# A change to a kernel

A Trainium2 kernel in raw Bass. Each change is traced through the code before it is run; then its result is given, and at the end why.

## The inputs

From the reference program:

~~~python
D_MODEL = 1024
BATCH = 1
SEQ = 256
DEPTH = 1
GLA_HEADS = 4
GLA_DK = D_MODEL // 16
GLA_DV = D_MODEL // 8
GLA_LOWRANK = 16
GLA_TAU = 16.0
GLA_CHUNK = 64
MOBA_HEADS = 4
MOBA_DH = 128
MOBA_BLOCK = 256
MOBA_TOPK = 3
MOBA_QCHUNK = 32
NUM_BUCKETS = 32
MAX_DISTANCE = 128
MAX_EXACT = NUM_BUCKETS // 2
D_FF = 2816
FFN_RES = 0.5
EPS = 1e-6
N_MOD = 9
GLA_QK_W = GLA_HEADS * GLA_DK
GLA_V_W = GLA_HEADS * GLA_DV
MOBA_W = MOBA_HEADS * MOBA_DH
IN_SIZES = (GLA_QK_W, GLA_QK_W, GLA_V_W, GLA_LOWRANK, GLA_V_W, MOBA_W, MOBA_W, MOBA_W, D_MODEL, D_MODEL)
IN_WIDTH = sum(IN_SIZES)
DEPTH_2 = 2
HEAD_DIM = 64
CONV_CH = 256
CONV_WIDTH = 3
HGRN_HEADS = 4
HGRN_DK = 64
HGRN_DV = 64
HGRN_QK = HGRN_HEADS * HGRN_DK
HGRN_WIDTH = HGRN_HEADS * HGRN_DV
CHUNK = 64
FOX_HEADS = 8
FOX_WIDTH = FOX_HEADS * HEAD_DIM
Q_BLOCK = 128
MIX_WIDTH = CONV_CH + HGRN_WIDTH + FOX_WIDTH
MIX_IN = sum(MIX_IN_SIZES)
MASK_VALUE = -1e30
_drawn_inputs = setup_inputs
def setup_inputs(seed=0):
    out = dict(first_inputs(seed))
    for name, value in second_inputs(seed + 1).items():
        if name != "x":
            out[name + "_2"] = value
    return out
def setup_inputs(seed=0):
    import zlib
    import numpy as np
    out = dict(_drawn_inputs(seed))
    spreads = {}
    factors = {'b_ada': 4.005,
     'norm_ff1': 4.383,
     'norm_mix': 2.799,
     'b_gla_lr': 5.848,
     'gla_norm': 6.442,
     'norm_ff2': 4.536,
     'ffn1_norm_2': 3.597,
     'hgrn_out_gain_2': 8.0,
     'fox_q_gain_2': 8.0,
     'fox_k_gain_2': 8.0,
     'ffn2_norm_2': 5.39}
    for name, (base, spread) in spreads.items():
        noise = np.random.default_rng([zlib.crc32(name.encode()), seed]).standard_normal(out[name].shape)
        drawn = base * np.exp(spread * noise) if base else spread * noise
        out[name] = __import__('jax').numpy.asarray(drawn.astype(out[name].dtype))
    for name, factor in factors.items():
        out[name] = (out[name] * factor).astype(out[name].dtype)
    return out
~~~

## The kernel

This version passes the check below. Parts that the changes do not touch are left out, as marked.

~~~python
from contextlib import ExitStack
import concourse.bass as bass
from concourse import mybir
import numpy as np
F32 = mybir.dt.float32
F32R = mybir.dt.float32r
U8 = mybir.dt.uint8
ALU = mybir.AluOpType
ACT = mybir.ActivationFunctionType
AX_X = mybir.AxisListType.X
P = 128
T = 256
TT = T // P
D = 1024
KD = D // P
F = 2816
KF = F // P
RING = 4
SLOT = 2048
HI_LEAD = 3
LO_LEAD = 2
NMOD = 9
ADA = NMOD * KD
GROUPS = NMOD - 2
PIECE = D
DIRECT = 3
EPS = 1e-6
NEG = -1e30
LEVELS = [128, 64, 32, 16, 8, 4, 2, 1, 0]
MAX_EXACT, NUM_BUCKETS, MAX_DISTANCE = 16, 32, 128
LIN_FIRST = [3, 2, 2]
TAU = 16.0
GLA_CHUNKS = [("lq", 0, "f"), ("lk", 256, "f"), ("lv0", 512, "t"), ("lv1", 768, "t"),
# ... lines 34 to 36 left out
MIX_CHUNKS = [("g8", 1024, "f"), ("lq", 768, "f"), ("aq0", 1792, "f"), ("aq1", 2048, "f"),
              ("ak0", 2304, "f"), ("ak1", 2560, "f"), ("av0", 2816, "t"), ("g4", 0, "f"), ("av1", 3072, "t"),
              ("g6", 512, "f"), ("g12", 256, "f"), ("lv0", 1280, "t"), ("g0", 1536, "f")]
GLR_AT, GLR_N = 1024, 16
FF_AT, FF_N = 3328, 8
IN_CHUNKS = [GLA_CHUNKS, MIX_CHUNKS, MIX_CHUNKS]
ATT_HEADS = [4, 8, 8]
ATT_DH = [128, 64, 64]
ATT_FIRST = [10, 7, 7]
LIN_DV = [128, 64, 64]
Q_AT, K_AT = 4, 6
LIN_AT = [0, 2, 2]
def chunk_columns():
    cols, first = [], {}
    def add(name, counts):
        first[name] = len(cols)
        cols.extend(counts)
    def ffn(i):
        add(f"up{i}", [SLOT] * KF)
        add(f"down{i}", [KF // 2 * P] * (2 * KD))
# ... lines 57 to 67 left out
def att_slot(m, s, side):
    if m == 0:
        return s - ATT_FIRST[m] if side else None
    return 2 * (s - ATT_FIRST[m]) + side - 1
STEPS = [len(chunks) for chunks in IN_CHUNKS]
LIN_OUT = [13, 12, 12]
PAIRS = [[0, 1, 2, 3], [2, 3, 0, 1], [2, 3, 0, 1]]
COLS, FIRST = chunk_columns()
UNIT = {}
def count_units():
    n = 0
    names = sorted(FIRST, key=FIRST.get)
    for name in names:
        UNIT[name] = n
        n += {"up": KF, "do": KD, "br": KD, "ou": 4}.get(name[:2], 0)
        if name[:2] == "in":
            n += len(IN_CHUNKS[int(name[2:])])
count_units()
STATS = ["up0", "in0", "up1", "in1", "up3", "up4", "in2", "up5"]
FOLLOWS = {"down1": "up2", "down2": "in1", "out1": "up3", "down3": "up4", "down4": "in2", "out2": "up5"}
SPLITS = ["up0", "in0", "branch", "out0", "up1", "up2", "in1", "out1", "up3", "up4", "in2", "out2", "up5"]
C_IDENT, C_ANTI, C_HEAD, C_CAUSAL = 0, 128, 256, 384
C_N = 512
# ... lines 91 to 107 left out
    key, query = i[:, None], i[None, :]
# ... lines 109 to 114 left out
def build(nc, a, out):
    with ExitStack() as ctx:
        ctx.enter_context(nc.allow_non_contiguous_dma(reason="two vectors of a few elements"))
        def sb(name, shape, dt=F32):
            return ctx.enter_context(nc.sbuf_tensor(name, shape, dt))
        def sem(name):
            return ctx.enter_context(nc.semaphore(name))
        raw = sb("raw", [P, RING, SLOT])
        early = ExitStack()
        ada_early = early.enter_context(nc.sbuf_tensor("ada_early", [P, KD, 2 * D], F32))
# ... lines 125 to 137 left out
        mix_lo = place_of_in_turn.enter_context(nc.sbuf_tensor("mix_lo", [P, KD, T], F32R))
# ... lines 139 to 155 left out
        negc_parts = place_of_sq.enter_context(nc.sbuf_tensor("negc_parts", [P, T], F32R))
# ... lines 157 to 172 left out
        scratch = nc.dram_tensor("bias_by_distance", [4, 384], F32)
        intra = sb("intra", [P, 8, P])
        level_mask = sb("level_mask", [P, len(LEVELS) - 1, P], U8)
# ... lines 176 to 180 left out
        hhi = hidden.enter_context(nc.sbuf_tensor("hhi", [P, KF, T], F32R))
        hlo = hidden.enter_context(nc.sbuf_tensor("hlo", [P, KF, T], F32R))
# ... lines 183 to 185 left out
        mix_hi = place_of_aq_ak.enter_context(nc.sbuf_tensor("mix_hi", [P, KD, T], F32R))
# ... lines 187 to 191 left out
        lq, lk = gat[:, 16:18], gat[:, 18:20]
        mask_in = gat[:].rearrange("p a t -> p (a t)")[:, 0:(len(LEVELS) - 1) * P]
        early_sum = gat[:, 4:12].rearrange("p a t -> p (a t)")
        piece_sums = [intra[:].rearrange("p a c -> p (a c)")] * 5 + [gat[:, 12:16].rearrange("p a t -> p (a t)")] * 2
        bcum = sb("bcum", [P, 2, T])
        xqk = sb("xqk", [P, 2, 2, T])
# ... lines 198 to 202 left out
        psum = [ctx.enter_context(nc.psum_tensor(f"bank{i}", [P, 512], F32)) for i in range(4)]
        wide = ctx.enter_context(nc.psum_tensor("wide", [P, 1024], F32))
        ps_score = ctx.enter_context(nc.psum_tensor("ps_score", [P, 512], F32))
        ps_turn = ctx.enter_context(nc.psum_tensor("ps_turn", [P, 512], F32))
# ... lines 207 to 211 left out
        causal = const[:, C_CAUSAL:C_CAUSAL + P]
        def pick(hd):
            return pick_parts[:, hd:hd + 1].to_broadcast([P, P])
        landed = [sem(f"landed{i}") for i in range(RING)]
        hi_ready = sem("hi_ready")
# ... lines 217 to 274 left out
        A_GLAN, A_BGL, A_HG, A_FQ, A_FK = 112, 113, 115, 117, 119
        B_FF1, B_MIX, B_FF2, B_LB, B_CONV = 0, 16, 32, 48, 52
        A_ROWS, B_ROWS = 121, 64
        def rows(ap):
            return ap.rearrange("l (k c) -> (l k) c", c=P)
# ... lines 280 to 286 left out
        for at, name in ((A_HG, "hgrn_out_gain_2"), (A_FQ, "fox_q_gain_2"), (A_FK, "fox_k_gain_2")):
# ... lines 288 to 301 left out
        later_loads += [(prob[0:NUM_BUCKETS, :], a["by_distance"][0:NUM_BUCKETS]),
                        (prob_t[0:4, :], a["by_distance"][NUM_BUCKETS:])]
        w2 = a["ffn1_w_in_2"], a["ffn2_w_in_2"]
        ffn_w = [(a["w_ff1_gate"][0], a["w_ff1_up"][0], a["w_ff1_down"][0]),
                 (a["w_ff2_gate"][0], a["w_ff2_up"][0], a["w_ff2_down"][0])]
        for layer in range(2):
            for n in range(2):
                w = w2[n][layer]
                ffn_w.append((w[:, 0:F], w[:, F:2 * F], a[f"ffn{n + 1}_w_out_2"][layer]))
        in_w = [a["w_in"][0], a["w_mix_in_2"][0], a["w_mix_in_2"][1]]
        out_w = [a["w_out"][0], a["w_mix_out_2"][0], a["w_mix_out_2"][1]]
        def norm_gain(name):
            if name in ("up0", "in0", "up1"):
                j = ("up0", "in0", "up1").index(name)
                return gain[:, j], mod[:, 3 * j * KD:(3 * j + 1) * KD]
            at = {"up2": B_FF1, "in1": B_MIX, "up3": B_FF2, "up4": B_FF1 + 8, "in2": B_MIX + 8, "up5": B_FF2 + 8}[name]
            return vec_b[:, at:at + 8], zero8
        def next_gain(name):
            if name == "down1":
                return gain_f[:]
            return norm_gain(FOLLOWS[name])[0] if name in FOLLOWS else None
        def tiles_of(tile, m, it=0, per=0):
            if isinstance(it, int):
                return tile[:, m]
            return tile[:, bass.ds(it * per + m, 1)].rearrange("p a t -> p (a t)")
        def column(tile, m, it=0, per=0):
            return tile[:, m:m + 1] if isinstance(it, int) else tile[:, bass.ds(it * per + m, 1)]
        def residual_gate(i):
            return [half[:, 0:8], half[:, 8:16]][i] if i < 2 else half8
        def seg(name):
            return FIRST[name], UNIT[name]
        def kview(tile, slot, k, width):
            return tile[:, slot, 0:k * width].rearrange("p (k c) -> p k c", k=k)
        def score_bank(m, t):
            return ps_mod if m and t % 2 else ps_score
        def up_turns(eng, i, step, after_first=None):
            wide_ = 2 if i == 0 else 1
            turns = (KF - HI_LEAD) // RING
            if after_first:
                for t in range(RING):
                    step(t)
                    if t == 0:
                        after_first()
            with eng.Fori(1 if after_first else 0, turns, wide_) as it:
                for t in range(wide_ * RING):
                    step(t, it)
            for t in range(turns * RING, KF):
                step(t)
        class Chain:
            def __init__(self, eng, done):
                self.eng, self.done, self.n = eng, done, 0
            def __call__(self, ins):
                self.n += 1
                ins.then_inc(self.done, 1)
                self.eng.wait_ge(self.done, self.n)
        block = ctx.enter_context(nc.Block())
        @block.sync
        def _(sp):
            def load(n, parts, it=0):
                sp.wait_ge(lo_ready, it * RING + n + 1)
                for dst, src in parts:
                    sp.dma_start(dst, src).then_inc(landed[n % RING], 16)
            def up_parts(i, n, t, it=0):
                wg, wu, _ = ffn_w[i]
                v = kview(raw, n % RING, KD, 2 * P)
                return [(v[:, :, j * P:(j + 1) * P],
                         w[:, bass.ds(it * RING * P + t * P, P)].rearrange("(k p) c -> p k c", p=P))
                        for j, w in enumerate((wg, wu))]
            def down_parts(i, n, d, it=0):
                wd = ffn_w[i][2]
                v = kview(raw, n % RING, KF // 2, P)
                src = wd[(d % 2) * (F // 2):(d % 2 + 1) * (F // 2), bass.ds(it * 2 * P + d // 2 * P, P)]
                src = src.rearrange("(k p) c -> p k c", p=P)
                return [(v[:, 0:6], src[:, 0:6]), (v[:, 6:11], src[:, 6:11])]
# ... lines 376 to 389 left out
            def plain(w, n, at):
                v = kview(raw, n % RING, KD, 256)
                src = w[:, at:at + 256].rearrange("(k p) c -> p k c", p=P)
                return [(v[:, 4 * j:4 * j + 4], src[:, 4 * j:4 * j + 4]) for j in range(2)]
# ... lines 394 to 411 left out
            for k in range(KD):
                if k == KD - 2:
                    load(0, up_parts(0, 0, 0))
                parts = [slice(0, 2 * D)] if k < KD - 1 else [slice(0, D), slice(D, 2 * D)]
                for j, c in enumerate(parts):
                    sp.dma_start(ada_early[:, k, c], a["w_ada"][0, k * P:(k + 1) * P, c]
# ... lines 418 to 423 left out
            for layer in (1, 2):
                ffn(2 * layer)
                mixer(layer)
                ffn(2 * layer + 1)
            for tt in range(TT):
                sp.wait_ge(out_taken, 2 * (tt + 1))
                sp.dma_start(out[0, tt * P:(tt + 1) * P], u[:].rearrange("p k t -> p (k t)")[:, tt * D:(tt + 1) * D]
                             ).then_inc(stored, 16)
            sp.wait_ge(stored, 16 * TT)
        @block.gpsimd
        def _(pool):
            link = Chain(pool, pool_done)
            norms = [0]
            def ada_load(j, it=0):
                if j >= 2:
                    pool.wait_ge(ada_step, it * RING + j - 1)
                k, at = j % KD, (2 + j // KD) * D
                src = a["w_ada"][0, k * P:(k + 1) * P, at:at + D] if isinstance(it, int) else \
                    a["w_ada"][0, k * P:(k + 1) * P, bass.ds(it * (RING * D // KD) + at, D)]
                pool.dma_start(ada_raw[:, j % 2], src).then_inc(ada_landed[j % 2], 16)
            def square_tile(k, first, last):
                if first:
                    link(nc.gpsimd.tensor_tensor(sumsq[:], h[:, k], h[:, k], ALU.mult))
                    return
                link(nc.gpsimd.tensor_tensor(sq[:], h[:, k], h[:, k], ALU.mult))
                ins = nc.gpsimd.tensor_tensor(sumsq[:], sumsq[:], sq[:], ALU.add)
                if last:
                    ins.then_inc(summed, 1)
                    norms[0] += 1
                else:
                    link(ins)
            def sum_of_squares(ready, at, tiles, extra=None):
                if norms[0]:
                    pool.wait_ge(stat, norms[0])
                for k in range(KD):
                    if extra:
                        extra(k)
                    if k % tiles == 0:
                        pool.wait_ge(ready, at + k // tiles + 1)
                    square_tile(k, k == 0, k == KD - 1)
            def sums_over_units(name, tiles, extra=None):
                sum_of_squares(evacuated, 2 + UNIT[name], tiles, extra)
            def final_squares(k):
                pool.wait_ge(evacuated, 2 + UNIT["down1"] + k + 1)
                dst = sumsq_f if k == 0 else sq
                link(nc.gpsimd.tensor_scalar(sq[:], h[:, k], vec_a[:, A_FIN + k:A_FIN + k + 1], 1.0, ALU.mult, ALU.mult))
                link(nc.gpsimd.tensor_tensor(dst[:], sq[:], sq[:], ALU.mult))
                if k:
                    link(nc.gpsimd.tensor_tensor(sumsq_f, sumsq_f, sq[:], ALU.add))
            def halves(tile, s):
                v = tile.rearrange("p a (n b s) -> p (a n) b s", b=2, s=s)
                return v[:, :, 0], v[:, :, 1]
            def level_diffs(m, l):
                s = LEVELS[l]
                bl, br = halves(bcum[:], s)
                dl, dr = halves(dec[:, l % 2], s)
                if l == 0:
                    pool.wait_ge(bcum_ready, m + 1)
                elif l >= 2:
                    pool.wait_ge(xqk_ready, m * (len(LEVELS) - 1) + l - 1)
                if s == P:
                    nc.gpsimd.tensor_copy(dr, br)
# ... lines 486 to 492 left out
            def level_scale(m, l):
                s = LEVELS[l]
                dl, dr = halves(dec[:, l % 2], s)
                xl, xr = halves(xqk[:, l % 2], s)
                pool.wait_ge(decays, m * (len(LEVELS) - 1) + l + 1)
                if m and l == 0:
                    pool.wait_ge(lk_ready, 2 * m)
                if l >= 2:
                    pool.wait_ge(level_ready, m * len(LEVELS) + l - 1)
                nc.gpsimd.tensor_tensor(xl, halves(lk, s)[0], dl, ALU.mult)
                nc.gpsimd.tensor_tensor(xr, halves(lq, s)[1], dr, ALU.mult).then_inc(xqk_ready, 1)
            def conv(m):
                x_, c_, b_, y, tmp = gat[:, 4:6], gat[:, 6:8], gat[:, 12:14], u[:, 0:2], gat[:, 10:12]
                pool.wait_ge(evacuated, 2 + UNIT[f"in{m}"] + [name for name, _, _ in MIX_CHUNKS].index("g12") + 1)
                link(nc.gpsimd.tensor_tensor(x_, x_, c_, ALU.mult))
                def tap(w, hp):
                    at = B_CONV + 6 * (m - 1) + 2 * w + hp
                    return vec_b[:, at:at + 1]
# ... lines 511 to 517 left out
            def mixer(m):
                if m:
                    nc.gpsimd.memset(in_turn[:], 0.0).then_inc(qz_clear, 1)
                for s in range(STEPS[m]):
                    if m == 0 and s == 2:
                        pool.wait_ge(mod_ready, 2 * (4 + 3))
                        nc.gpsimd.memset(intra[:], 0.0).then_inc(intra_clear, 1)
                    if m == 0 and s < KD - 1:
                        ada_load(5 * KD + 2 + 2 * s)
# ... lines 527 to 534 left out
            def affine(name, dst):
                g, b = norm_gain(name)
                i = STATS.index(name)
                for kk in range(4):
                    pool.wait_ge(scaled, 4 * i + kk + 1)
                    for k in (2 * kk, 2 * kk + 1):
                        ins = nc.gpsimd.tensor_scalar(dst[:, k], dst[:, k], g[:, k:k + 1], b[:, k:k + 1],
                                                      ALU.mult, ALU.add)
                    ins.then_inc(u_ready, 1)
# ... lines 544 to 575 left out
            def split_hi(n, it=0):
                cols = COLS[n]
                act.wait_ge(landed[n % RING], it * 32 + 32 * (n // RING + 1))
                act.wait_ge(chunk_used, it * RING + n + 1)
                nc.scalar.copy(whi[:, n % RING, 0:cols], raw[:, n % RING, 0:cols]).then_inc(hi_ready, 1)
            def split_ahead(n, it=0):
                if n + HI_LEAD < len(COLS):
                    split_hi(n + HI_LEAD, it)
            def split_u(name, ready, at):
                for kk in range(4):
                    act.wait_ge(ready, at + kk + 1)
                    nc.scalar.copy(uhi[:, 2 * kk:2 * kk + 2], u[:, 2 * kk:2 * kk + 2]).then_inc(uhi_ready, 2)
            def root_of_mean(name):
                i = STATS.index(name)
                act.wait_ge(stat, i + 1 + (i > 2))
                w = T if i < 3 else T + TT
                nc.scalar.activation(rstd[:, 0:w], ps_stat[:, 0:w], ACT.Sqrt, bias=eps[:], scale=1.0 / D).then_inc(rms, 1)
            def norm(name):
                root_of_mean(name)
                split_u(name, u_ready, 4 * STATS.index(name))
            def gained_hi(g, e, k, it=0, per=0, per_e=0):
                act.wait_ge(evacuated, it * per_e + 2 + e + 1)
                nc.scalar.activation(tiles_of(uhi, k, it, per), tiles_of(h, k, it, per), ACT.Identity,
                                     scale=column(g, k, it, per)).then_inc(uhi_ready, 1)
            def final_norms():
                act.wait_ge(stat_f, 1)
                act.wait_ge(mean_f, 1)
                nc.scalar.activation(rstd[:, 0:T], sumsq_f, ACT.Sqrt, scale=1.0 / D).then_inc(rms_f, 1)
                nc.scalar.activation(rstd_f, ps_stat[:, 0:T], ACT.Sqrt, bias=eps[:], scale=1.0 / D).then_inc(rms_f, 1)
# ... lines 605 to 625 left out
                def down(t, it=0):
                    split_ahead(n0 + t, it)
                    if t % 2 and g is not None:
                        gained_hi(g, e0 + t // 2, t // 2, it, 2, 2)
# ... lines 630 to 634 left out
            def att_exp(m, t):
                if t is None or not 0 <= t < ATT_HEADS[m]:
                    return
                c = sum(ATT_HEADS[:m]) + t + 1
                act.wait_ge(max_ready, c)
                if c > 1:
                    act.wait_ge(prob_turned, c - 1)
                for j, (lo, hi) in enumerate(((0, P), (P, 3 * P))):
                    nc.scalar.activation(prob[:, lo:hi], score_bank(m, t)[:, lo:hi], ACT.Exp,
                                         bias=st_max[:, t % 2, 2 + j:3 + j],
                                         accum_out=st_max[:, t % 2, 4 + j:5 + j]).then_inc(exp_ready, 1)
            def lin_root(m, xs, w):
                act.wait_ge(lin_stat, m + 1)
                link(nc.scalar.activation(xs, wide[:, 0:w * T].rearrange("p (k t) -> p k t", t=T), ACT.Ln, bias=eps[:],
                                          scale=1.0 / LIN_DV[m]))
                nc.scalar.activation(xs, xs, ACT.Exp, scale=-0.5).then_inc(lin_rms, 1)
            def split_mixed_hi(m, pairs=range(4)):
                for kk in pairs:
                    if m and kk == 0:
                        act.wait_ge(conv_ready, m)
                    elif kk < 2:
                        act.wait_ge(lin_mixed, m + 1)
                    else:
                        act.wait_ge(att_taken, sum(ATT_HEADS[:m + 1]))
                    nc.scalar.copy(mix_hi[:, 2 * kk:2 * kk + 2], u[:, 2 * kk:2 * kk + 2]).then_inc(uhi_ready, 2)
# ... lines 660 to 774 left out
        def _(dve):
            link = Chain(dve, dve_done)
            def split_lo(n, it=0):
                cols = COLS[n]
                dve.wait_ge(hi_ready, it * RING + n + 1)
                nc.vector.tensor_tensor(wlo[:, n % RING, 0:cols], raw[:, n % RING, 0:cols],
                                        whi[:, n % RING, 0:cols].bitcast(F32), ALU.subtract).then_inc(lo_ready, 1)
            def split_lo_half(n, side):
                if n >= len(COLS):
                    return
                c = slice(side * COLS[n] // 2, (side + 1) * COLS[n] // 2)
                dve.wait_ge(hi_ready, n + 1)
                ins = nc.vector.tensor_tensor(wlo[:, n % RING, c], raw[:, n % RING, c], whi[:, n % RING, c].bitcast(F32),
                                              ALU.subtract)
                if side:
                    ins.then_inc(lo_ready, 1)
            def split_ahead(n, it=0):
                if n + LO_LEAD < len(COLS):
                    split_lo(n + LO_LEAD, it)
            def split_u(name):
                q = SPLITS.index(name)
                for kk in range(4):
                    s = slice(2 * kk, 2 * kk + 2)
                    dve.wait_ge(uhi_ready, KD * q + 2 * kk + 2)
                    nc.vector.tensor_tensor(ulo[:, s], u[:, s], uhi[:, s].bitcast(F32), ALU.subtract
                                            ).then_inc(ulo_ready, 2)
            def gained_lo(q, g, k, it=0, per=0):
                dve.wait_ge(uhi_ready, it * per + KD * q + k + 1)
                nc.vector.scalar_tensor_tensor(out=tiles_of(ulo, k, it, per), in0=tiles_of(h, k, it, per),
                                               scalar=column(g, k, it, per),
                                               in1=tiles_of(uhi, k, it, per).bitcast(F32),
                                               op0=ALU.mult, op1=ALU.subtract).then_inc(ulo_ready, 1)
            def scale_u(name):
                dve.wait_ge(rms, STATS.index(name) + 1)
                link(nc.vector.reciprocal(rstd[:, 0:T], rstd[:, 0:T]))
                for kk in range(4):
                    s = slice(2 * kk, 2 * kk + 2)
                    nc.vector.tensor_tensor(u[:, s], h[:, s], by_token(2), ALU.mult).then_inc(scaled, 1)
            def norm(name):
                scale_u(name)
                split_u(name)
            def by_token(n):
                return rstd[:, 0:T].unsqueeze(1).to_broadcast([P, n, T])
            def scale_of(name):
                dve.wait_ge(rms, STATS.index(name) + 1)
                link(nc.vector.reciprocal(rstd[:], rstd[:]))
            def final_norms():
                dve.wait_ge(stat_f, 1)
                link(nc.vector.tensor_scalar(sq_f, ps_stat[:, 0:T], EPS, EPS * EPS * D, ALU.mult, ALU.add))
                nc.vector.tensor_tensor(sumsq_f, ps_stat[:, T:2 * T], sq_f, ALU.add).then_inc(mean_f, 1)
                dve.wait_ge(rms_f, 1)
                link(nc.vector.reciprocal(rstd[:, 0:T], rstd[:, 0:T]))
            def final_residual():
                dve.wait_ge(rms_f, 2)
                link(nc.vector.reciprocal(rstd_f, rstd_f))
                for k in range(KD):
                    ins = nc.vector.scalar_tensor_tensor(out=h[:, k], in0=h[:, k], scalar=vec_a[:, A_FIN + k:A_FIN + k + 1],
                                                         in1=rstd_f, op0=ALU.mult, op1=ALU.mult)
                link(ins)
            def early_sum_step(k, half_=None):
                c = slice(0, 2 * D) if half_ is None else slice(half_ * D, (half_ + 1) * D)
                dve.wait_ge(early_landed[k + (half_ or 0)], 16)
                if k == DIRECT:
                    ins = nc.vector.tensor_scalar(early_sum[:, c], ada_early[:, k, c], c_act[:, k:k + 1], None, ALU.mult)
                else:
                    dve.wait_ge(early_step, k - DIRECT)
                    ins = nc.vector.scalar_tensor_tensor(out=early_sum[:, c], in0=ada_early[:, k, c],
                                                         scalar=c_act[:, k:k + 1], in1=early_sum[:, c],
                                                         op0=ALU.mult, op1=ALU.add)
                ins.then_inc(early_step, 1)
# ... lines 845 to 857 left out
            def group_take(g, it=0):
                lo = (2 + g) * KD
                if isinstance(it, int):
                    dst, bias = mod[:, lo:lo + KD], vec_a[:, A_ADA + lo:A_ADA + lo + KD]
                else:
                    dst = mod[:, bass.ds(it * RING + lo, KD)]
                    bias = vec_a[:, bass.ds(it * RING + A_ADA + lo, KD)]
                dve.wait_ge(mod_ready, it + 2 * (g + 3))
                nc.vector.tensor_tensor(dst, ps_mod[:, 0:KD], bias, ALU.add).then_inc(mod_taken, 1)
            def gain_make(j, at):
                link(nc.vector.tensor_scalar(gain[:, j], mod[:, (3 * j + 1) * KD:(3 * j + 2) * KD], 1.0, None, ALU.add))
                nc.vector.tensor_tensor(gain[:, j], gain[:, j], vec_a[:, at:at + 8], ALU.mult).then_inc(mods, 1)
# ... lines 870 to 925 left out
            def log_gates(m):
                z, l_, la, t_ = gat[:, 8:10], gat[:, 6:8], gat[:, 10:12], gat[:, 4:6]
                dve.wait_ge(l_ready, [1, 3, 5][m])
                link(nc.vector.tensor_scalar(la, z, 0.0, None, ALU.min))
                link(nc.vector.tensor_tensor(la, la, l_, ALU.subtract))
                if m:
                    link(nc.vector.tensor_tensor(la, la, gat[:, 14:16], ALU.add))
                    link(nc.vector.tensor_scalar(t_, z, 0.0, None, ALU.max))
                    nc.vector.tensor_tensor(t_, t_, l_, ALU.add).then_inc(kexp_in, 1)
                for hp in range(2):
                    for tt in range(TT):
                        v = la[:, hp, tt * P:(tt + 1) * P]
                        ins = nc.vector.tensor_tensor_scan(bcum[:, hp, tt * P:(tt + 1) * P], v, v, 0.0, ALU.add, ALU.bypass)
                ins.then_inc(bcum_ready, 1)
            def keys_and_forget_gates(m):
                dve.wait_ge(kexp_out, m)
                for hp in range(2):
                    j = 2 * (m - 1) + hp
                    nc.vector.tensor_scalar(lk[:, hp], lk[:, hp], lb[:, 4 + j:5 + j], None, ALU.mult
                                            ).then_inc(lk_ready, 1)
                dve.wait_ge(f_log, m)
                link(nc.vector.tensor_scalar(f_gate, f_gate, 0.0, None, ALU.min))
                link(nc.vector.tensor_tensor(f_gate, f_log1p, f_gate, ALU.subtract))
                nc.vector.tensor_scalar(negc_parts[:], const[:, 0:T], 0.0, None, ALU.mult)
                link(nc.vector.tensor_tensor_scan(negc, f_gate, f_gate, 0.0, ALU.add, ALU.bypass))
                link(nc.vector.tensor_copy(negc_parts[0:8], negc))
                nc.vector.tensor_tensor(negc_parts[32:40], negc, negc_parts[0:8].bitcast(F32), ALU.subtract
                                        ).then_inc(negc_ready, 1)
            def level_take(m, l):
                dve.wait_ge(level_ready, m * len(LEVELS) + l + 1)
                if m == 0 and l == 1:
                    dve.wait_ge(intra_clear, 1)
                if l == 0:
                    ins = nc.vector.tensor_copy(cross[:], wide[:].rearrange("p (a b c) -> p a b c", b=2, c=P)[:, :, 0])
                else:
                    ins = nc.vector.copy_predicated(intra[:], level_mask[:, l - 1].unsqueeze(1).to_broadcast([P, 8, P]),
                                                    wide[:].rearrange("p (a c) -> p a c", c=P))
                ins.then_inc(level_taken, 1)
            def softmax(m, t):
                c = sum(ATT_HEADS[:m]) + t
                st = st_max[:, t % 2]
                ps = score_bank(m, t)
                dve.wait_ge(scores_ready, c + 1)
                nc.vector.reduce_max(st[:, 0:1], ps[:, 0:P], AX_X)
                link(nc.vector.reduce_max(st[:, 1:2], ps[:, P:3 * P], AX_X))
                nc.vector.tensor_scalar(st[:, 2:4], st[:, 0:2], -1.0, None, ALU.mult).then_inc(max_ready, 1)
                dve.wait_ge(exp_ready, 2 * c + 2)
                link(nc.vector.reciprocal(st[:, 6:8], st[:, 4:6]))
                nc.vector.tensor_scalar(prob[:, 0:P], prob[:, 0:P], st[:, 6:7], None, ALU.mult)
                nc.vector.tensor_scalar(prob[:, P:3 * P], prob[:, P:3 * P], st[:, 7:8], None, ALU.mult
                                        ).then_inc(prob_ready, 1)
            def prob_take(m, t):
                c = sum(ATT_HEADS[:m]) + t
                dve.wait_ge(prob_turned, c + 1)
                nc.vector.tensor_copy(prob_t[:], ps_turn[:, 0:3 * P]).then_inc(prob_t_ready, 1)
            def att_take(m, t):
                c = sum(ATT_HEADS[:m]) + t
                dve.wait_ge(att_ready, c + 1)
                if m == 0:
                    ins = nc.vector.tensor_copy(u[:, 4 + t], ps_stat[:, T:2 * T])
                else:
                    q = slice(64 * (t % 2), 64 * (t % 2) + 64)
                    ins = nc.vector.tensor_copy(u[q, 4 + t // 2], ps_stat[q, T:2 * T])
                ins.then_inc(att_taken, 1)
            def qk_square(m, tile):
                nc.vector.tensor_tensor(qk_sq[:, 0:2], tile[:, 0:2], tile[:, 0:2], ALU.mult).then_inc(qk_squared, 1)
                nc.vector.tensor_tensor(qk_sq[:, 2:4], tile[:, 2:4], tile[:, 2:4], ALU.mult).then_inc(qk_squared, 1)
            def qk_norm(m, j):
                dve.wait_ge(qk_root, 2 * (m - 1) + j + 1)
# ... lines 995 to 1001 left out
                for b in range(2):
                    r = slice(64 * b, 64 * b + 64)
                    ins = nc.vector.scalar_tensor_tensor(out=by_head[r, :, b], in0=aq[r], scalar=vec_a[r, at:at + 1],
                                                         in1=qk_sq[r], op0=ALU.mult, op1=ALU.mult)
                    link(ins)
            def take(m, s):
# ... lines 1008 to 1012 left out
                if name == "lq":
                    dst = lq
                elif name == "lk":
                    dst = lk
                elif name[:2] in ("lv", "av"):
                    c = 256 * int(name[2])
                    dst = (lv if name[0] == "l" else av)[:, :, c:c + 256]
                elif name[:2] in ("aq", "ak"):
                    c = 2 * int(name[2])
                    dst = (aq if name[1] == "q" else ak)[:, c:c + 2]
# ... lines 1023 to 1025 left out
                if m == 0:
                    factor = {"lq": 64 ** -0.5, "aq": ATT_DH[0] ** -0.5}.get(name[:2], 1.0)
                    ins = v.tensor_scalar(dst, ps, factor, None, ALU.mult)
                elif kind == "f":
                    ins = v.tensor_tensor(dst, ps, by_token(2), ALU.mult)
                else:
                    for tt in range(TT):
                        ins = v.tensor_scalar(dst[:, tt], ps[:, tt], rstd[:, T + tt:T + tt + 1], None, ALU.mult)
                ins.then_inc(evacuated, 1)
            def att_phase(m, t):
                if t is None:
                    return
                if 3 <= t < ATT_HEADS[m] + 3:
                    att_take(m, t - 3)
                if 2 <= t < ATT_HEADS[m] + 2:
                    prob_take(m, t - 2)
                if 0 <= t < ATT_HEADS[m]:
                    softmax(m, t)
            def lin_gate(m, lin, xs, ds):
                at = A_GLAN if m == 0 else A_HG + m - 1
                dve.wait_ge(lin_rms, m + 1)
                link(nc.vector.scalar_tensor_tensor(out=lin, in0=lin, scalar=vec_a[:, at:at + 1], in1=xs,
                                                    op0=ALU.mult, op1=ALU.mult))
                dve.wait_ge(gate_sig, [1, 3, 4][m])
                nc.vector.tensor_tensor(lin, lin, ds, ALU.mult).then_inc(lin_mixed, 1)
            def split_mixed_lo(m, pairs):
                q = SPLITS.index("branch" if m == 0 else f"out{m}")
                for kk in pairs:
                    c = slice(2 * kk, 2 * kk + 2)
                    dve.wait_ge(uhi_ready, KD * q + 2 * PAIRS[m].index(kk) + 2)
                    nc.vector.tensor_tensor(mix_lo[:, c], u[:, c], mix_hi[:, c].bitcast(F32), ALU.subtract
                                            ).then_inc(ulo_ready, 2)
            def mixer(m):
# ... lines 1059 to 1063 left out
                for s in range(STEPS[m]):
# ... lines 1065 to 1075 left out
                    if m == 0 and s == 1:
                        dve.wait_ge(pe_z, 1)
                        for hp in range(2):
                            ins = nc.vector.tensor_scalar(gat[:, 8 + hp], wide[:, hp * T:(hp + 1) * T],
                                                          vec_a[:, A_BGL + hp:A_BGL + hp + 1], None, ALU.add)
                        ins.then_inc(z_ready, 1)
                    if s == LIN_FIRST[m]:
# ... lines 1083 to 1088 left out
                    for side in range(2):
# ... lines 1090 to 1092 left out
                        if side == 0 and s == LIN_OUT[m] + (m == 0):
                            dve.wait_ge(lin_ready, m + 1)
                            nc.vector.tensor_copy(lin, wide[:, 0:w * T].rearrange("p (k t) -> p k t", t=T)
                                                  ).then_inc(lin_taken, 1)
                    take(m, s)
                    l = s - LIN_FIRST[m] - 1
                    if 0 <= l < len(LEVELS):
                        level_take(m, l)
                    if m and s == STEPS[m] - 1:
# ... lines 1102 to 1153 left out
            for tile, value in ((ones, 1.0), (eps, EPS), (zero8, 0.0), (half8, 0.5)):
                nc.vector.memset(tile[:], value).then_inc(set_up, 1)
            dve.wait_ge(consts, 16)
            nc.vector.tensor_tensor(pick_parts[:], const[:, C_IDENT:C_IDENT + 8], const[:, C_IDENT + 32:C_IDENT + 40],
# ... lines 1158 to 1167 left out
            for k in range(KD):
                dve.wait_ge(x_turned, k + 1)
                nc.vector.tensor_copy(h[:, k], wide[:, k % 2 * 512:k % 2 * 512 + T]).then_inc(x_taken, 1)
            l0, l1 = vec_b[:, B_LB:B_LB + 2], vec_b[:, B_LB + 2:B_LB + 4]
            link(nc.vector.tensor_tensor(lbt[:, 8:10], l0, l1, ALU.max))
# ... lines 1173 to 1201 left out
            dve.wait_ge(masks_in, 16)
            nc.vector.tensor_copy(level_mask[:].rearrange("p n c -> p (n c)"), mask_in)
            dve.wait_ge(toe_psum, 1)
            nc.vector.tensor_tensor(toe_row, ps_turn[0:4, 0:384], prob_t[0:4, :], ALU.add
                                    ).then_inc(toe_sb, 1)
            dve.wait_ge(later, 16 * len(later_loads))
            for l in range(2):
                g = vec_b[:, B_MIX + 8 * l:B_MIX + 8 * l + 8].unsqueeze(2).to_broadcast([P, KD, FF_N])
                nc.vector.tensor_tensor(wff[:, l], wff[:, l], g, ALU.mult).then_inc(wff_ready, 1)
            ffn(0)
# ... lines 1212 to 1220 left out
            for layer in (1, 2):
# ... lines 1222 to 1227 left out
                ffn(2 * layer + 1)
            for c in range(TT * KD // 4):
                dve.wait_ge(out_turned, c + 1)
                nc.vector.tensor_copy(u[:].rearrange("p k t -> p (k t)")[:, c * 512:(c + 1) * 512],
                                      wide[:, c % 2 * 512:(c % 2 + 1) * 512]).then_inc(out_taken, 1)
        @block.tensor
        def _(pe):
            mm = nc.tensor.matmul
            def three(dst, wh, wl, xh, xl, first, last):
                mm(dst, wh, xh, start=first, stop=False)
                mm(dst, wh, xl, start=False, stop=False)
                return mm(dst, wl, xh, start=False, stop=last)
            def chunk_in(n, it=0):
                pe.wait_ge(lo_ready, it * RING + RING + n + 1)
            def bank_free(e, it=0, per=1):
                pe.wait_ge(evacuated, it * per + e + 1)
            def feature_tiles(n, dst, tiles, width, kt, waits=None):
                vh, vl = kview(whi, n % RING, KD, width), kview(wlo, n % RING, KD, width)
                for j in tiles:
                    c = slice(j * P, (j + 1) * P)
                    for k in range(kt):
                        if waits is not None and j == 0 and k % 2 == 0:
                            pe.wait_ge(ulo_ready, waits + k + 2)
                        ins = three(dst[:, j * T:(j + 1) * T], vh[:, k, c], vl[:, k, c], uhi[:, k], ulo[:, k],
                                    k == 0, k == kt - 1)
                return ins
            def token_tiles(n, dst, tiles):
                vh, vl = kview(whi, n % RING, KD, 256), kview(wlo, n % RING, KD, 256)
                for tt in tiles:
                    c = slice(tt * P, (tt + 1) * P)
                    for k in range(KD):
                        d = dst[:, tt * 256:(tt + 1) * 256]
                        mm(d, uhi[:, k, c], vh[:, k], start=k == 0, stop=False)
                        mm(d, uhi[:, k, c], vl[:, k], start=False, stop=False)
                        ins = mm(d, ulo[:, k, c], vh[:, k], start=False, stop=k == KD - 1)
                return ins
            def mod_vector(sums):
                for j in range(KD):
                    ins = mm(ps_mod[:, j:j + 1], sums[:, j * P:(j + 1) * P], ones[:, 0:1], start=True, stop=True)
                ins.then_inc(mod_ready, 2)
            def early_tile(k):
                pe.wait_ge(early_landed[k], 16)
                for j in range(2 * KD):
                    ins = mm(ps_mod[:, j:j + 1], ada_early[:, k, j * P:(j + 1) * P], c_act[:, k:k + 1],
                             start=k == 0 and j == 0, stop=False)
                ins.then_inc(early_direct, 1)
            def group_sum(g, it=0):
                pe.wait_ge(ada_step, it * RING + (g + 1) * KD)
                mod_vector(piece_sums[g])
            def norm(name):
                i = STATS.index(name)
                pe.wait_ge(summed, i + 1 + (i > 2))
                ins = mm(ps_stat[:, 0:T], ones[:], sumsq[:], start=True, stop=True)
                if i > 2:
                    for tt in range(TT):
                        ins = mm(ps_stat[:, T + tt:T + tt + 1], sumsq[:, tt * P:(tt + 1) * P], ones[:, 0:1],
                                 start=True, stop=True)
                ins.then_inc(stat, 1)
            def final_norms():
                pe.wait_ge(summed, 4)
                mm(ps_stat[:, 0:T], ones[:], sumsq[:], start=True, stop=True).then_inc(stat, 1)
                mm(ps_stat[:, T:2 * T], ones[:], sumsq_f, start=True, stop=True).then_inc(stat_f, 1)
            def ffn(i, stats=None):
                n0, e0 = seg(f"up{i}")
                waits = KD * SPLITS.index(f"up{i}")
                def step(t, it=0):
                    if i == 0 and t % KD == KD - 1:
                        group_sum(t // KD, it)
                    chunk_in(n0 + t, it)
                    bank_free(e0 + t, it, RING)
                    feature_tiles(n0 + t, acc[(e0 + t) % 2], range(2), 2 * P, KD, waits if t == 0 else None
                                  ).then_inc(chunk_used, 1)
# ... lines 1300 to 1302 left out
                with pe.Fori(0, 2 * KD // RING, wide_) as it:
                    for t in range(wide_ * RING):
                        if i == 0 and t == 1:
                            group_sum(2, it)
                        m, side = t // 2, t % 2
                        chunk_in(n0 + t, it)
                        if side == 0:
                            bank_free(e0 + m, it, 2)
                        if t < 2:
                            pe.wait_ge(hlo_ready, KF * i + KF // 2 * (side + 1))
                        vh = kview(whi, (n0 + t) % RING, KF // 2, P)
                        vl = kview(wlo, (n0 + t) % RING, KF // 2, P)
                        for k in range(KF // 2):
                            kk = side * (KF // 2) + k
                            ins = three(acc[(e0 + m) % 2][:, 0:T], vh[:, k], vl[:, k], hhi[:, kk], hlo[:, kk],
                                        kk == 0, kk == KF - 1)
                        ins.then_inc(chunk_used, 1)
            def level_column(hd, tt):
                return (4 * (hd % 2) + 2 * (hd // 2) + tt) * P
            def level_scores(m, l):
                s = LEVELS[l]
                c = m * len(LEVELS) + l
                if c:
                    pe.wait_ge(level_taken, c)
                if s:
                    pe.wait_ge(xqk_ready, m * (len(LEVELS) - 1) + l + 1)
                for hd in range(4):
                    r, hp = slice(64 * (hd % 2), 64 * (hd % 2) + 64), hd // 2
                    key = xqk[:, l % 2] if s else lk
                    query = xqk[:, l % 2] if s else lq
                    if l == 0:
                        j = level_column(hd, 0)
                        ins = mm(wide[:, j:j + P], key[r, hp, 0:P], query[r, hp, P:T], start=True, stop=True)
                    else:
                        for tt in range(TT):
                            c = slice(tt * P, (tt + 1) * P)
                            j = level_column(hd, tt)
                            ins = mm(wide[:, j:j + P], key[r, hp, c], query[r, hp, c], start=True, stop=True)
                ins.then_inc(level_ready, 1)
            def lin_out(m):
                dv = LIN_DV[m]
                pe.wait_ge(level_taken, (m + 1) * len(LEVELS))
                for hd in range(4):
                    vals = [lv[:, tt, hd * dv:(hd + 1) * dv] for tt in range(TT)]
                    if m == 0:
                        dst = wide[:, hd * T:(hd + 1) * T]
                    else:
                        dst = wide[64 * (hd % 2):64 * (hd % 2) + 64, hd // 2 * T:(hd // 2 + 1) * T]
                    j = level_column(hd, 0) // P
                    mm(dst[:, 0:P], vals[0], intra[:, j], start=True, stop=True)
                    mm(dst[:, P:T], vals[0], cross[:, j // 2], start=True, stop=False)
                    ins = mm(dst[:, P:T], vals[1], intra[:, j + 1], start=False, stop=True)
                ins.then_inc(lin_ready, 1)
            def lin_norm(m):
                pe.wait_ge(lin_sq, m + 1)
                w = LIN_DV[m] * 4 // P
                xs = xqk[:].rearrange("p a b t -> p (a b t)")
                for j in range(w // 2):
                    ins = mm(wide[:, j * 512:(j + 1) * 512], ones[:] if m == 0 else same_head,
                             xs[:, j * 512:(j + 1) * 512], start=True, stop=True)
                ins.then_inc(lin_stat, 1)
            def att_scores(m, t):
                c = sum(ATT_HEADS[:m]) + t
                if c:
                    pe.wait_ge(exp_ready, 2 * c if t == 0 or m == 0 else 2 * c - 2)
                if m == 0:
                    q, k = aq[:, t], ak[:, t]
# ... lines 1370 to 1374 left out
                if m and t == 0:
                    pe.wait_ge(qk_normed, m)
                    pe.wait_ge(negc_ready, m)
                for dst, qs, n in ((ps[:, 0:P], slice(0, P), P), (ps[:, P:3 * P], slice(P, T), T)):
                    mm(dst, q[:, qs], k[:, 0:n], start=True, stop=False)
                    if m == 0:
                        ins = mm(dst, anti, toe[:, t, T - n:T], start=False, stop=True)
                    else:
                        mm(dst, pick(t), negc_parts[:, 0:n], start=False, stop=False)
                        ins = mm(dst[:, n - P:n], ident_r[:], causal_r[:], start=False, stop=True)
                ins.then_inc(scores_ready, 1)
            def att_turn(m, t):
                c = sum(ATT_HEADS[:m]) + t
                pe.wait_ge(prob_ready, c + 1)
                if c:
                    pe.wait_ge(prob_t_ready, c)
                for j in range(3):
                    ins = nc.tensor.transpose(ps_turn[:, j * P:(j + 1) * P], prob[:, j * P:(j + 1) * P], ident)
                ins.then_inc(prob_turned, 1)
            def att_out(m, t):
                c = sum(ATT_HEADS[:m]) + t
                dh = ATT_DH[m]
                pe.wait_ge(prob_t_ready, c + 1)
                if c:
                    pe.wait_ge(att_taken, c)
                vals = [av[:, tt, t * dh:(t + 1) * dh] for tt in range(TT)]
                r = slice(0, P) if m == 0 else slice(64 * (t % 2), 64 * (t % 2) + 64)
                dst = ps_stat[r, T:2 * T]
                mm(dst[:, 0:P], vals[0], prob_t[:, 0:P], start=True, stop=True)
                mm(dst[:, P:T], vals[0], prob_t[:, P:2 * P], start=True, stop=False)
                mm(dst[:, P:T], vals[1], prob_t[:, 2 * P:3 * P], start=False, stop=True).then_inc(att_ready, 1)
            def att_phase(m, t):
                if t is None:
                    return
                if 0 <= t < ATT_HEADS[m]:
                    att_scores(m, t)
                if 1 <= t < ATT_HEADS[m] + 1:
                    att_turn(m, t - 1)
                if 2 <= t < ATT_HEADS[m] + 2:
                    att_out(m, t - 2)
            def qk_stat(m, j):
                c = 2 * (m - 1) + j
                for half_, ps in enumerate((ps_turn, ps_score)):
                    pe.wait_ge(qk_squared, 2 * c + half_ + 1)
                    mm(ps[:], same_head, qk_sq[:].rearrange("p k t -> p (k t)")[:, 512 * half_:512 * half_ + 512],
                       start=True, stop=True).then_inc(qk_summed, 1)
            def mixer(m):
                n0, e0 = seg(f"in{m}")
# ... lines 1423 to 1430 left out
                for s in range(STEPS[m]):
# ... lines 1432 to 1446 left out
                    if m == 0 and s == 0:
# ... lines 1448 to 1450 left out
                        pe.wait_ge(dve_glr, 1)
                        for hp in range(2):
                            ins = mm(wide[:, hp * T:(hp + 1) * T], wgl[:, hp * P:(hp + 1) * P], glr,
                                     start=True, stop=True)
                        ins.then_inc(pe_z, 1)
                    if m and s in (Q_AT, K_AT):
                        qk_stat(m, s == K_AT)
                    l = s - LIN_FIRST[m] - 1
                    if 0 <= l < len(LEVELS):
                        level_scores(m, l)
                    if m == 0 and s == LIN_OUT[m]:
# ... lines 1462 to 1551 left out
_INS = ["x", "c", "w_ada", "b_ada", "norm_ff1", "w_ff1_gate", "w_ff1_up", "w_ff1_down", "norm_mix", "w_in", "w_gla_lr",
# ... lines 1553 to 1556 left out
def kernel(**inputs):
# ... lines 1558 to 1563 left out
    for name, value in {**given, "shape_constants": constants, "level_masks": masks,
                        "by_distance": by_distance}.items():
        arrays[f"in_{name}"] = value
        aps[name] = nc.dram_tensor(f"in_{name}", value.shape, mybir.dt.from_np(value.dtype), kind="ExternalInput").ap()
    out = nc.dram_tensor("out", (1, T, D), F32, kind="ExternalOutput").ap()
# ... lines 1569 to 1572 left out
~~~

## The check

Each version is built for the chip and then run in the instruction-level simulator with its race detector on. The run must end, and the outputs must be finite and agree with the reference within bounds. A version can fail by a data race, a semaphore race, a deadlock, NaN or inf, wrong values, a read of memory that it has not written, or a refusal by the build. The simulator fills memory that was never written with NaN and refuses most reads of bytes that still belong to an earlier tile.

## Change 1, to the kernel above

~~~diff
--- before.py
+++ after.py
@@ -332,6 +332,8 @@
             return FIRST[name], UNIT[name]
         def kview(tile, slot, k, width):
             return tile[:, slot, 0:k * width].rearrange("p (k c) -> p k c", k=k)
+        def later_half(tile, s):
+            return tile.rearrange("p (n b s) -> p n b s", b=2, s=s)[:, :, 1]
         def score_bank(m, t):
             return ps_mod if m and t % 2 else ps_score
         def up_turns(eng, i, step, after_first=None):
@@ -957,6 +959,12 @@
                     dve.wait_ge(intra_clear, 1)
                 if l == 0:
                     ins = nc.vector.tensor_copy(cross[:], wide[:].rearrange("p (a b c) -> p a b c", b=2, c=P)[:, :, 0])
+                elif LEVELS[l]:
+                    s_ = LEVELS[l]
+                    into = intra[:].rearrange("p a (n b s) -> p a n b s", b=2, s=s_)[:, :, :, 1]
+                    where = later_half(level_mask[:, l - 1], s_).unsqueeze(1).to_broadcast([P, 8, P // (2 * s_), s_])
+                    ins = nc.vector.copy_predicated(into, where,
+                                                    wide[:, 0:512].rearrange("p (a n s) -> p a n s", a=8, s=s_))
                 else:
                     ins = nc.vector.copy_predicated(intra[:], level_mask[:, l - 1].unsqueeze(1).to_broadcast([P, 8, P]),
                                                     wide[:].rearrange("p (a c) -> p a c", c=P))
@@ -1333,6 +1341,12 @@
                     if l == 0:
                         j = level_column(hd, 0)
                         ins = mm(wide[:, j:j + P], key[r, hp, 0:P], query[r, hp, P:T], start=True, stop=True)
+                    elif s:
+                        for tt in range(TT):
+                            c = slice(tt * P, (tt + 1) * P)
+                            j = level_column(hd, tt) // 2
+                            ins = mm(wide[:, j:j + P // 2].rearrange("p (n s) -> p n s", s=s), key[r, hp, c],
+                                     later_half(query[r, hp, c], s), start=True, stop=True)
                     else:
                         for tt in range(TT):
                             c = slice(tt * P, (tt + 1) * P)
~~~

### Trace

1. The diff, hunk by hunk.
   - Hunk 1 adds `later_half(tile, s)`, a view of the last axis as (n, b=2, s), keeping b=1. It allocates nothing.
   - Hunk 2, in `level_take`: levels with nonzero `LEVELS[l]` and l≥1 now copy from `wide[:, 0:512]` (viewed 8 × n × s) into the b=1 columns of `intra`, under the b=1 columns of `level_mask[:, l - 1]`. Semaphores `level_ready`, `level_taken` and `intra_clear` stay.
   - Hunk 3, in `level_scores`: for l=1..7 the moving operand is the later half of the query columns, 64 columns instead of 128. The destination is `wide[:, j:j + 64]` with j = `level_column(hd, tt) // 2`. Levels 0 and 8 keep their layout.

2. Shapes. `LEVELS = [128, 64, 32, 16, 8, 4, 2, 1, 0]`, so s runs over 64..1 in the new branch.
   - For l=1, s=64: n=1. `query[r, hp, c]` is [64, 128], `later_half` gives [64, 1, 64], and the destination is [128, 1, 64].
   - For l=4, s=8: the moving operand is [64, 8, 8] and the destination [128, 8, 8].
   - For l=7, s=1: both carry 64 × 1.
   - In `level_take`, `into` is [P, 8, n, s] with n = 64/s, `where` is [P, n, s] unsqueezed and broadcast to [P, 8, n, s], and the data view is [P, 8, n, s]. The element counts are all 512.

   Three free dimensions already appear on `halves(bcum[:], s)`, though there on the Pool engine. The printed Vector code does give 3-free-dimension views in `l == 0` (p, a, c is only two). Is a third free dimension a problem for `copy_predicated`? The Trainium skill describes an operand as a start address with `step_elem`/`num_elem` pairs in a 4-D tensor layout, and mentions a 3-D pattern layout for the tensor-tensor form. Three free dimensions fit either, since the partition is carried apart. No refusal follows.

3. Do packed positions agree between writer and reader? `level_column` is (4·(hd%2) + 2·(hd//2) + tt)·128, so the halved j is a·64 with a = 4·(hd%2) + 2·(hd//2) + tt. The values are:
   - hd 0: 0 and 64
   - hd 2: 128 and 192
   - hd 1: 256 and 320
   - hd 3: 384 and 448

   The reader takes a=8 groups of 64 from column 0, and writes group a into `intra[:, a]`. `lin_out` reads `intra[:, j]` with j = `level_column(hd, 0) // P` = a. The indices agree.

4. Are any needed columns lost? At level s, `nc.gpsimd.tensor_tensor(xl, halves(lk, s)[0], dl, ...)` puts scaled keys in the earlier half of each pair, and `xr` puts scaled queries in the later half. A useful score therefore has its query in the later half, and later-half columns are exactly those kept. The mask's builder is partly left out (`shape_constants`), but the data admits no other useful column. `intra` at untouched places keeps its value: zero from `nc.gpsimd.memset(intra[:], 0.0)` in m=0, waited on at `intra_clear`, and later the same masked places are overwritten. The arithmetic is sound.

5. Cross-engine ordering on `wide`. For l=1 of m=0, PE waits `level_taken` ≥ 1, so the l=0 copy out is done. The l=1 matmuls then increment `level_ready` to 2, and DVE waits `level_ready` ≥ 2. A middle trip, m=1, l=4, gives c=13: PE waits `level_taken` ≥ 13 and DVE waits `level_ready` ≥ 14. The last packed level, l=7, is followed by l=8, whose full-width writes wait `level_taken` ≥ c again. The semaphore counts are unchanged, and PE against DVE is ordered.

6. Who writes the read bytes? For one level, eight matmuls write 64 columns each, on 128 output partitions, covering columns 0..511. `start=True` clears bits over the bank for each matmul, but every group is a single matmul with `start=True, stop=True`, so nothing accumulates afterwards and no partial sum is lost. No unwritten byte is read.

7. Banks inside one level. `wide` is [P, 1024] fp32, which is two banks: columns 0..511 and 512..1023. Before the change, `level_column` gave:
   - hd 0: 0, 128
   - hd 2: 256, 384 (first bank)
   - hd 1: 512, 640
   - hd 3: 768, 896 (second bank)

   The factor 4·(hd%2) separates by bank exactly the heads that differ in `r = slice(64 * (hd % 2), 64 * (hd % 2) + 64)`. Operands on partitions 0..63 occupy array rows 0..63, and those on 64..127 occupy rows 64..127, so these are two different row tiles with K=64.

   After the change all eight destinations lie in columns 0..511. Does that put two row tiles into one bank with no wait? At l=1, in issue order:
   - hd 0, tt 0: rows 0..63, columns 0..63
   - hd 0, tt 1: rows 0..63, columns 64..127
   - hd 1, tt 0: rows 64..127, columns 256..319
   - hd 1, tt 1: rows 64..127, columns 320..383
   - hd 2: rows 0..63, columns 128..255
   - hd 3: rows 64..127, columns 384..511

   Each writes all 128 partitions, hence all four quadrants of the first bank. No `wait_ge` stands inside the `for hd` loop; the only increment is on the last matmul.

8. Does queue order cover this? The Trainium skill (TensorE and PSUM) says matmuls start and complete in program order, yet those on different row groups run concurrently, starting about 4 ns apart. It also says different row tiles may not access one PSUM bank at the same time, that software must order them, and that two such writes of one tiling mode to one bank × quadrant raise a collision at 4 or more fp32 columns. Disjoint columns do not help. Here each write has 64 columns, so hd 0 tt 1 and hd 1 tt 0 overlap in the first bank. The same happens at hd 1→2 and hd 2→3, for l=1..7.

9. Do other printed places share the pattern, which would suggest it is tolerated?
   - `lin_out` contracts over 128 tokens on full rows; with m≥1 it changes column tiles only.
   - `att_scores` for m≥1 uses `pick(t)` and `negc_parts` over all 128 partitions; its q/k lines are left out.
   - `level_scores` at l=0 and l=8 keeps row tiles in separate banks.

   No printed line mixes row tiles in one bank, so the unsplit layout is new with this change.

10. Weighing. Shapes, mask, packed indices and semaphore counts hold. The fault is the collapse of heads 0/2 and 1/3 into the first bank of `wide`, with different row tiles and no wait, first met at m=0, l=1. It recurs on every schedule, and values would otherwise be right. The forecast is a PSUM bank conflict reported as a race; the remaining doubt is whether the detector models row tiles.

Verdict before the run: it fails with a data race (chance of passing: 12 in 100).

### Result

The version failed with a data race.

~~~text
PsumBankConflict: PSUM bank conflict (core 0): PE WRITE(wide) and the earlier PE WRITE(wide) both use PSUM bank 4, partitions 0-31, and nothing orders them: the earlier instruction is PE instruction #2021 and engine PE is only synchronized with PE instructions through #1971. PSUM collision: two Tensor Engine matmuls from different row tiles (stationary operands at SBUF partitions 0 and 64, tiling mode 64x128) write the same PSUM bank quadrant (partitions 0-127 and 0-127) without ordering. The PE array runs different row tiles of one tiling mode concurrently; on trn2 this is NRT error 1004 (PSUM_COLLISION) at 4 or more fp32 columns per matmul and silently wrong sums at 1-2 columns.
Prior Instruction I-7913 :  PE Matmult out=[dt.float32@wide_set+64:[[1024, 128], [1, 64]]] in=[dt.float32@xqk_set+704:[[1024, 64], [1, 64]], dt.float32@xqk_set+640:[[1024, 64], [1, 128]]] start_tensor_calc=True stop_tensor_calc=True tile_size=(64, 128) tile_position=(0, 0) 
Current Instruction I-7914 :  PE Matmult out=[dt.float32@wide_set+256:[[1024, 128], [1, 64]]] in=[dt.float32@xqk_set+66112:[[1024, 64], [1, 64]], dt.float32@xqk_set+66048:[[1024, 64], [1, 128]]] start_tensor_calc=True stop_tensor_calc=True tile_size=(64, 128) tile_position=(64, 0) 
~~~

## Trying a fix

Steps 7 and 8 found this fault. I-7913 is hd 0, tt 1 at `wide` column 64, row 0; I-7914 is hd 1, tt 0 at column 256, row 64. Halving `j` puts both in bank 4. Keep the unhalved `j`, and read 64 of every 128 columns.

~~~diff
--- before.py
+++ after.py
@@ -965,5 +965,5 @@
                     where = later_half(level_mask[:, l - 1], s_).unsqueeze(1).to_broadcast([P, 8, P // (2 * s_), s_])
                     ins = nc.vector.copy_predicated(into, where,
-                                                    wide[:, 0:512].rearrange("p (a n s) -> p a n s", a=8, s=s_))
+                                                    wide[:].rearrange("p (a b n s) -> p a b n s", a=8, b=2, s=s_)[:, :, 0])
                 else:
                     ins = nc.vector.copy_predicated(intra[:], level_mask[:, l - 1].unsqueeze(1).to_broadcast([P, 8, P]),
@@ -1345,5 +1345,5 @@
                         for tt in range(TT):
                             c = slice(tt * P, (tt + 1) * P)
-                            j = level_column(hd, tt) // 2
+                            j = level_column(hd, tt)
                             ins = mm(wide[:, j:j + P // 2].rearrange("p (n s) -> p n s", s=s), key[r, hp, c],
                                      later_half(query[r, hp, c], s), start=True, stop=True)
~~~

Even heads write only columns 0..511 and odd heads only 512..1023, so each bank sees one row tile per level; `level_taken` separates levels. Writer and reader both place group a at column 128a, and the 64 columns read are exactly those written. No space or count changes. The remaining risk is a fault the collision hid, chiefly `copy_predicated` with three free dimensions and a broadcast mask, or mask contents from left-out lines. Chance of passing: 86 in 100.

The patched version passed the check.

The run confirms unhalved `j` and the matching read together, not each hunk alone; the patched version was not run on a chip. It also shows that three free dimensions and a broadcast mask pass in `copy_predicated`. The patch cures the fault without a wait. It gives up only the packing into one bank and keeps the 64-column matmuls and copies. The printed lines show no other place to mend.

## Why change 1 failed

The rule is the one on the Trainium skill's PSUM page: two TensorE writes from different row tiles of one tiling mode need an order when they share a bank and quadrant, even in disjoint columns. Before the change, the 512-column distance between even and odd heads protected these lines. A chip would be harmed: each matmul writes 64 fp32 columns, and the measured outcome at 4 or more is error 1004. This kernel was not run on a chip.

The trace in hindsight. Steps 7 and 8 decided it, and both hold.

Step 2 is false where it says the printed Vector code "does give 3-free-dimension views in `l == 0`": that view, `"p (a b c) -> p a b c"` indexed at `[:, :, 0]`, keeps two free dimensions. It is also false that three free dimensions "already appear on `halves(bcum[:], s)`": `halves` returns `v[:, :, 0]` and `v[:, :, 1]` of `"p a (n b s) -> p (a n) b s"`, which keep two. The step's conclusion stands, since the patched version builds with three in `copy_predicated`.

The result settles step 10's doubt whether the detector models row tiles. Step 4 left the mask's builder open (`shape_constants` is named as left out); the patched version, with the same later-half selection, agrees with the reference. Step 9 left the q/k lines of `att_scores` open.

To carry over. When matmul outputs are packed closer together in PSUM, list the bank, the quadrants and the row tile of each one. Two unordered writes from different row tiles of one tiling mode, such as those of K=64 operands at partitions 0 and 64, must not share a bank and quadrant, even in disjoint columns.
